# A change to a kernel

A Trainium2 kernel in raw Bass. Each change is traced through the code before it is run; then its result is given, and at the end why.

## The inputs

From the reference program:

~~~python
D_MODEL = 1024
BATCH = 1
SEQ = 512
DEPTH = 2
CTX_LEN = 256
GRID_W = 64
HEAD_DIM = 64
N_HEADS_A = 8
N_KV_A = 2
N_HEADS_B = 8
N_KV_B = 2
WINDOW = 128
BLOCK = 128
D_FF = -(-8 * D_MODEL // (3 * 256)) * 256
ROPE_THETA = 10000.0
NORM_EPS = 1e-6
NEG_INF = -1e30
Q_A = N_HEADS_A * HEAD_DIM
KV_A = N_KV_A * HEAD_DIM
Q_B = N_HEADS_B * HEAD_DIM
KV_B = N_KV_B * HEAD_DIM
IN_SIZES = (Q_A, KV_A, KV_A, Q_B, KV_B, KV_B, D_MODEL, D_MODEL)
IN_COLS = Q_A + 2 * KV_A + Q_B + 2 * KV_B + 2 * D_MODEL
ROPE_BASE = 10000.0
RW_HEADS = 4
RW_HEAD_DIM = 64
RW_DIM = RW_HEADS * RW_HEAD_DIM
RW_DECAY_RANK = 32
RW_A_RANK = 32
RW_V_RANK = 32
RW_GATE_RANK = 64
RW_GN_EPS = 64e-5
RW_IN = 3 * RW_DIM + RW_DECAY_RANK + RW_A_RANK + RW_GATE_RANK
RET_HEADS = 4
RET_HEAD_DIM = 64
RET_DIM = RET_HEADS * RET_HEAD_DIM
RET_CHUNK = 128
RET_IN = 4 * RET_DIM
MLA_HEADS = 8
MLA_NOPE = 64
MLA_ROPE = 32
MLA_V = 64
MLA_Q_RANK = 384
MLA_KV_RANK = 256
MLA_DIM = MLA_HEADS * MLA_V
ATTN_BLOCK = 128
def setup_inputs(seed=0):
    out = dict(first_inputs(seed))
    for name, value in second_inputs(seed + 1).items():
        if name != "x":
            out[name + "_2"] = value
    return out
def setup_inputs(seed=0):
    import zlib
    import numpy as np
    out = dict(_drawn_inputs(seed))
    spreads = {}
    factors = {'b_ada': 2.802,
     'norm1_g': 8.0,
     'norm2_g': 4.044,
     'q_norm_g': 8.0,
     'k_norm_g': 8.0,
     'sink_a': 8.0,
     'rw_w2_2': 3.706,
     'rw_a0_2': 3.879,
     'rw_k_k_2': 3.875,
     'rw_gn_w_2': 2.873,
     'rw_gn_b_2': 8.0,
     'rw_v0_2': 200.0,
     'mla_q_norm_2': 7.486,
     'mla_kv_norm_2': 4.463,
     'rw_v1_2': 8.0,
     'rw_v2_2': 8.0}
    for name, (base, spread) in spreads.items():
        noise = np.random.default_rng([zlib.crc32(name.encode()), seed]).standard_normal(out[name].shape)
        drawn = base * np.exp(spread * noise) if base else spread * noise
        out[name] = jnp.asarray(drawn.astype(out[name].dtype))
    for name, factor in factors.items():
        out[name] = (out[name] * factor).astype(out[name].dtype)
    return out
~~~

## The kernel

This version passes the check below. Parts that the changes do not touch are left out, as marked.

~~~python
from contextlib import ExitStack
import numpy as np
import concourse.bass as bass
from concourse import mybir
F32 = mybir.dt.float32
F32R = mybir.dt.float32r
I32 = mybir.dt.int32
ALU = mybir.AluOpType
ACT = mybir.ActivationFunctionType
AX_X = mybir.AxisListType.X
P = 128
D = 1024
KD = D // P
S = 512
C = 256
T = S + C
DEPTH = 2
HD = 64
HEADS = 8
# ... lines 20 to 22 left out
KF = DFF // P
EPS = 1e-6
NEG = -1e30
# ... lines 26 to 28 left out
SPLIT = 2
ADA_COLS = 256
Z_KA, Z_VA, Z_KB, Z_VB, Z_QA, Z_QB, Z_GA, Z_GB = 0, 1, 2, 3, 4, 8, 12, 20
Z_TILES = 28
# ... lines 33 to 37 left out
Q_RANK, KV_RANK, NOPE, ROPE = 384, 256, 64, 32
# ... lines 39 to 56 left out
    at = 0
# ... lines 58 to 108 left out
    parts = {"final1": columns(a["final_norm_g"]), "final2": columns(a["final_norm_2"])}
# ... lines 110 to 135 left out
    before = i[:, None] < i[None, :]
# ... lines 137 to 147 left out
    before, after = np.where(i[None, :] >= i[:, None], 0.0, NEG), np.where(i[None, :] <= i[:, None], 0.0, NEG)
# ... lines 149 to 159 left out
    row, to = (i % CHUNK)[:, None], np.arange(CHUNK)[None, :]
# ... lines 161 to 179 left out
    at, where, rows = 0, {}, []
# ... lines 181 to 186 left out
    def __init__(self, sem):
        self.sem, self.base = sem, 0
    def at(self, n):
        return self.base + n
class Chain:
    def __init__(self, sem):
        self.sem, self.base, self.step, self.loop = sem, 0, 0, None
    def link(self, engine, ins):
        self.step += 1
        ins.then_inc(self.sem, 1)
        value = self.base + self.step
        engine.wait_ge(self.sem, value if self.loop is None else self.loop + value)
    def enter(self, i, per):
        self.base, self.step = self.base + self.step, 0
# ... lines 201 to 203 left out
        self.base, self.step, self.loop = self.base + times * self.per, 0, None
class Gemm:
    def __init__(self, tiles, body, units, parts, segs):
        self.tiles, self.body, self.units, self.parts, self.segs = tiles, body, units, parts, segs
        self.turns = (tiles - 2) // body if (tiles - 2) // body >= 2 else 0
# ... lines 209 to 219 left out
def build(nc, dram, where, where1, where2, where3, n_units):
    with ExitStack() as ctx:
        counts = []
        def count(name):
            counts.append(Count(ctx.enter_context(nc.semaphore(name))))
            return counts[-1]
# ... lines 226 to 228 left out
        def at(name, shape, offset=None, dt=F32):
            if offset is None:
                offset = place["end"]
                place["end"] += -(-4 * int(np.prod(shape[1:])) // 32) * 32
            return nc.alloc_sbuf_tensor_at(name, shape, dt, offset=offset, align_bytes=32), offset
        ring, _ = at("ring", [P, RING, UNIT])
        xL, _ = at("xL", [P, KD, S])
        xC, _ = at("xC", [P, KD, C])
        hL, h_at = at("hL", [P, KD, S])
        hC, _ = at("hC", [P, KD, C])
        low, _ = at("low", [P, KD * T], h_at, F32R)
        high, high_at = at("high", [P, KD * T], None, F32R)
        arena, arena_at = at("arena", [P, Z_TILES * T])
        arena_r, _ = at("arena_r", [P, Z_TILES * T], arena_at, F32R)
        small, _ = at("small", [P, sum(n for _, n in where.values())])
        const, _ = at("const", [P, sum(n for _, n in where1.values())])
        mod, _ = at("mod", [P, 48, 2])
        gain, _ = at("gain", [P, 2, KD, 2])
        eps, _ = at("eps", [P, 2])
        stat, _ = at("stat", [P, 32])
        neg_sink, _ = at("neg_sink", [P, 8])
        keep, _ = at("keep", [P, SHIFTED])
        decay_end, _ = at("decay_end", [P, 2, S // CHUNK])
        tmp, _ = at("tmp", [P, 2, T])
        work, work_at = at("work", [P, 2, T])
        rstd, _ = at("rstd", [P, 2, T])
        vtok, _ = at("vtok", [P, T // P, 2 * P])
        w_high, _ = at("w_high", [P, SPLIT, UNIT], work_at, F32R)
# ... lines 257 to 262 left out
        high_f, _ = at("high_f", [P, KD * T], high_at)
        low_f, _ = at("low_f", [P, KD * T], h_at)
        inv_rms, _ = at("inv_rms", [P, S], cond_at)
        const3, _ = at("const3", [P, sum(n for _, n in where3.values())], cond_at + 4 * S)
        inverses, _ = at("inverses", [P, 4, 2, 4, CHUNK], scan_at)
        related, _ = at("related", [P, 4, 4, CHUNK], scan_at + 8192)
        end_mix, _ = at("end_mix", [P, 4, 4, 2, CHUNK], scan_at + 12288)
        states, _ = at("states", [P, S // CHUNK, 2, CHUNK], scan_at + 20480)
        early, _ = at("early", [P, 4, 4, CHUNK], h_at)
        reads, _ = at("reads", [P, 4, 4, CHUNK], h_at + 4096)
        start_mix, _ = at("start_mix", [P, 4, 4, 2, CHUNK], h_at + 8192)
# ... lines 274 to 278 left out
        high_ready = count("high_ready")
        low_ready = count("low_ready")
# ... lines 281 to 292 left out
        pool_ready = count("pool_ready")
# ... lines 294 to 299 stand in the diff
            at, _ = where[name]
            return small[:, at + n:at + n + w]
        def con(name):
            at, n = where1[name]
# ... lines 304 to 310 stand in the diff
            def load(u, c, i):
                slot = (first + c) % RING
                src = weights[bass.ds(u, 1)].rearrange("a p c -> (a p) c") if i is not None else weights[u]
                if i is not None or u >= RING:
                    sync.wait_ge(unit_free.sem, u - RING + 1)
                sync.dma_start(ring[:, slot, :], src).then_inc(landed[slot].sem, 16)
# ... lines 317 to 328 left out
        def split_unit(act, dve, v, c, i, turns, w_high=w_high, w_low=w_low, SPLIT=SPLIT):
            slot, place = (stream["split"] + c) % SPLIT, (stream["used"] + c) % RING
            if act:
                wait_unit(act, stream["used"] + c, turns, i)
                if i is not None or stream["split"] + c >= SPLIT:
                    act.wait_ge(split_used.sem, v + (stream["split"] + 1 - SPLIT))
                act.activation(w_high[:, slot, :], ring[:, place, :], ACT.Copy).then_inc(unit_high.sem, 1)
            if dve:
# ... lines 337 to 357 stand in the diff
                if u < g.total + g.beyond and not (t == 0 and j in g.done):
                    split_unit(act, dve, u, u, None, 0)
        def gemm_tensor(pe, g, inner=(), late=None):
            assert not g.turns or (g.body * g.units) % RING == 0
            def emit(t, c, i):
# ... lines 363 to 367 left out
                for p, part in enumerate(g.parts):
                    for n, (unit, kt, k) in enumerate(part):
                        v = g.first + c * g.units + unit
# ... lines 371 to 377 stand in the diff
                        products = [(w, x) for w, x in ((hi_w, 1), (hi_w, 2), (lo_w, 1))]
                        for m, (w, x) in enumerate(products):
# ... lines 380 to 391 left out
        def wait_tile(engine, g, t):
            engine.wait_ge(split_used.sem, t * g.units + (stream["split"] + g.first + g.units))
# ... lines 394 to 420 left out
        K8 = [[(0, k, k) for k in range(KD)]]
        def segments(both):
            return [(0, S), (1, C)] if both else [(0, S)]
        CONST2 = Z_TILES * T - sum(n for _, n in where2.values())
        hiL = high[:, 0:KD * S].rearrange("p (k t) -> p k t", t=S)
        hiC = high[:, KD * S:].rearrange("p (k t) -> p k t", t=C)
        loL = low[:, 0:KD * S].rearrange("p (k t) -> p k t", t=S)
        loC = low[:, KD * S:].rearrange("p (k t) -> p k t", t=C)
        def split_h(both, L, Cc):
            return [[(L[:, k, :], hiL[:, k, :], loL[:, k, :])] +
                    ([(Cc[:, k, :], hiC[:, k, :], loC[:, k, :])] if both else []) for k in range(KD)]
# ... lines 432 to 457 left out
        class Modulation:
            gpsimd = sync = None
            BANK_AT = 7 * BANK
            def __init__(self, l, block0, blocks, when, places=()):
                self.l, self.block0, self.blocks, self.when, self.places = l, block0, blocks, when, places
                self.units = 2 * blocks
                assert len(when) == self.units and blocks <= 16
                self.last = when[-1]
                self.hooks = self.last + 4
# ... lines 467 to 500 left out
            def scalar_parts(self, act, t):
                if t == self.last + 1:
                    act.wait_ge(ada_used.sem, ada_used.at(self.units))
                    act.activation(rows[:, :], ps[:, self.BANK_AT:self.BANK_AT + ADA_COLS], ACT.Copy).then_inc(rows_out.sem, 1)
# ... lines 505 to 508 left out
            def finish_columns(self, dve, groups, sets):
# ... lines 510 to 519 left out
                first = 24 * g + KD
# ... lines 521 to 534 left out
        class ModulationBeside(Modulation):
            def __init__(self, l, block0, blocks, when, halves, after=None):
                super().__init__(l, block0, blocks, when)
                self.halves = halves
                self.sets, self.earlier = (1, after.units) if after else (0, 0)
                assert len(halves) <= 5 and self.earlier % len(halves) == 0
            def landed(self, n):
# ... lines 542 to 548 stand in the diff
                    src = dram["ada"][(self.l * 6 * D // ADA_COLS + self.block0) * 2 + n]
                    for m, half in enumerate(self.halves[n % len(self.halves)]):
                        sync.dma_start(half, src[:, m * 512:m * 512 + 512]).then_inc(self.landed(n).sem, 16)
# ... lines 552 to 571 left out
            def scalar_parts(self, act, i):
                if i == self.last + 1:
# ... lines 574 to 576 left out
                    act.activation(rows[:, :], ps[:, self.BANK_AT:self.BANK_AT + ADA_COLS], ACT.Copy).then_inc(rows_out.sem, 1)
                elif i == self.last + 2:
                    act.wait_ge(groups_in.sem, groups_in.at(self.sets + 1))
                    act.activation(rows[:, 0:64], ps[:, self.BANK_AT + ADA_COLS:self.BANK_AT + ADA_COLS + 64],
                                   ACT.Copy).then_inc(groups_out.sem, 1)
# ... lines 582 to 595 left out
            def _(sync):
                sync.dma_start(small[:, :], dram["small"]).then_inc(params_in.sem, 16)
                sync.dma_start(const[:, :], dram["const1"]).then_inc(params_in.sem, 16)
                sync.dma_start(cond[:, :, :], dram["cond"]).then_inc(params_in.sem, 16)
                sync.dma_start(xL[:, :, :], dram["x"]).then_inc(tokens_in.sem, 16)
                sync.dma_start(xC[:, :, :], dram["ctx"]).then_inc(tokens_in.sem, 16)
                first_mod.sync(sync)
                load_units(sync, RING)
                sync.wait_ge(params_in.sem, 48)
            @block.tensor
            def _(pe):
                pe.wait_ge(left_s.sem, 1)
                for t in range(first_mod.hooks):
                    first_mod.tensor_parts(pe, t)
            @block.vector
            def _(dve):
                dve.memset(eps[:, 0:1], EPS).then_inc(left_v.sem, 1)
                dve.memset(eps[:, 1:2], 64e-5).then_inc(left_v.sem, 1)
                dve.wait_ge(params_in.sem, 48)
                dve.tensor_tensor(col("attn0", 0, KD), col("final1", 0, KD), col("attn0", 0, KD), ALU.mult)
                for t in range(first_mod.hooks):
                    first_mod.vector_parts(dve, t)
            @block.scalar
            def _(act):
                act.wait_ge(params_in.sem, 48)
                act.activation(cond[:, :, :], cond[:, :, :], ACT.Silu).then_inc(left_s.sem, 1)
                act.wait_ge(tokens_in.sem, 32)
                for k in range(KD):
                    squares(act, k, [(0, S, xL), (S, C, xC)])
                for t in range(first_mod.hooks):
                    first_mod.scalar_parts(act, t)
            @block.gpsimd
            def _(pool):
                sum_squares(pool, T)
        first_mod.finish()
        left_v.base, left_s.base, params_in.base = 2, 1, 48
# ... lines 632 to 640 left out
                def _(pe):
                    mean_of_squares(pe, [(0, 0, S)])
                @block.scalar
                def _(act):
                    act.wait_ge(pe_ready.sem, pe_ready.at(1))
                    act.activation(rstd[:, 0, 0:S], bank(0), ACT.Abs_reciprocal_sqrt, bias=eps[:, 0:1]).then_inc(act_ready.sem, 1)
                @block.vector
                def _(dve):
                    dve.wait_ge(act_ready.sem, act_ready.at(1))
                    inverse_root(dve, rstd[:, 0, 0:S], bank(0), EPS, rstd[:, 1, 0:S])
                    for k in range(KD):
                        dve.scalar_tensor_tensor(xL[:, k, :], xL[:, k, :], gain_of(k), rstd[:, 0, 0:S], ALU.mult, ALU.mult)
# ... lines 653 to 657 left out
            def __init__(self, both, gain_of, shift_of=None):
                self.both, self.gain_of, self.shift_of = both, gain_of, shift_of
                self.total = T if both else S
                self.mean = ps[:, 6 * BANK:6 * BANK + self.total]
                self.segs = [(0, S, xL, hL)] + ([(S, C, xC, hC)] if both else [])
# ... lines 663 to 727 left out
            def __init__(self, gain_of, halves, twice=None):
                self.gain_of, self.halves, self.twice = gain_of, halves, twice
            def split(self):
                return [[(xL[:, k, :], *self.halves(k))] for k in range(KD)]
            def high(self, act, k, own):
                act.activation(self.halves(k)[0], xL[:, k, :], ACT.Copy, scale=self.gain_of(k)).then_inc(high_ready.sem, 1)
            def low(self, dve, k, own):
                hi, lo = self.halves(k)
                dve.wait_ge(high_ready.sem, high_ready.at(own + k + 1))
                dve.scalar_tensor_tensor(lo, xL[:, k, :], self.gain_of(k), hi.bitcast(F32), ALU.mult,
                                         ALU.subtract).then_inc(low_ready.sem, 1)
# ... lines 739 to 795 left out
        class FirstFinal:
            sync = scalar = None
            def gpsimd(self, pool):
                pool.wait_ge(vec_ready.sem, vec_ready.at(2))
                for k in range(KD):
                    chain_g.link(pool, pool.tensor_scalar(xL[:, k, :], xL[:, k, :], col("final1", k), None, ALU.mult))
                    pool.tensor_tensor(xL[:, k, :], xL[:, k, :], first_root[:, :], ALU.mult)
# ... lines 803 to 813 stand in the diff
                    first += g.tiles * g.units
# ... lines 815 to 822 left out
            def tensor(self, pe):
# ... lines 824 to 826 left out
                for g in self.gemms:
                    gemm_tensor(pe, g, self.inner, late)
                    finish_gemm(g)
# ... lines 830 to 837 stand in the diff
                        if self.normed and self.normed.late and t == 0 and g.first == 0:
# ... lines 839 to 843 left out
                self.evict.vector_end(dve, self.gemms[-1])
# ... lines 845 to 852 stand in the diff
                        if self.normed and self.normed.late and t == 0 and g.first == 0:
# ... lines 854 to 871 left out
            def advance(self):
# ... lines 873 to 878 left out
                if self.evict not in self.inner:
                    self.evict.finish()
                if self.beside:
# ... lines 882 to 889 stand in the diff
                c.base = base
            stream.update(at_start)
            for stage in stages:
# ... lines 893 to 899 left out
                elif name == "scalar":
                    stage.scalar(engine)
                else:
# ... lines 903 to 919 stand in the diff
                    run(sync, "sync", stages, saved)
                @block.tensor
                def _(pe):
                    run(pe, "tensor", stages, saved)
                @block.vector
                def _(dve):
                    run(dve, "vector", stages, saved)
                @block.scalar
                def _(act):
                    run(act, "scalar", stages, saved)
# ... lines 930 to 935 stand in the diff
                pass
# ... lines 937 to 940 left out
            def sums(self, pool, g):
# ... lines 942 to 944 left out
        class ToZ(Evict):
# ... lines 946 to 949 left out
            def scalar(self, act, g, t, c):
                if g.on_scalar:
                    wait_tile(act, g, t)
                    act.activation(z[:, bass.ds(t + g.z0, 1), S:T].rearrange("p a t -> p (a t)"),
                                   bank(4 * (c % 2) + 1, C), ACT.Copy).then_inc(left_s.sem, 1)
        def input_projection(l, normed):
            gemms = []
# ... lines 957 to 965 left out
        class Heads:
# ... lines 967 to 972 left out
            def __init__(self, l):
                self.l, self.both = l, l == 0
                self.square, self.root, self.part = (z[:, Z_GB + 5 + n, :] for n in range(3))
                self.of_norm, self.of_turn = list(self.normed), list(self.turned)
# ... lines 977 to 1068 left out
            def finish(self):
                for c, n in ((values_turned, 2), (values_out, 2), (sq_out, 5), (mean_in, 5), (mean_read, 5), (root_out, 5), (normed_out, 5),
# ... lines 1071 to 1080 stand in the diff
                return e * 1024 + (i % 2 * BANK if pairs[i]["keys"] <= BANK else 0)
            def clear_of(i):
# ... lines 1083 to 1089 left out
            with nc.Block() as block:
                @block.sync
                def _(sync):
                    for part in beside:
                        part.sync_parts(sync)
                @block.tensor
                def _(pe):
                    def scores(i):
                        pair = pairs[i]
                        for e in range(2):
                            if clear_of(i):
                                pe.wait_ge(exp_out.sem, exp_out.at(2 * (clear_of(i) - 1) + e + 1))
                            if pair["wide"] or e:
# ... lines 1103 to 1107 left out
                                if pair["wide"]:
                                    mm.then_inc(scores_in.sem, 1)
                        if not pair["wide"]:
                            mm.then_inc(scores_in.sem, 2)
                    def turn(j):
                        pair = pairs[j]
# ... lines 1114 to 1120 left out
                                mm = pe.transpose(ps[:, to:to + P], probs[:, j % 3, e, m * P:m * P + P], con("ident"))
                            mm.then_inc(turned_in.sem, 1)
# ... lines 1123 to 1130 stand in the diff
                                mm = pe.matmul(ps[e * HD:e * HD + HD, O_AT:O_AT + P], pair["values"][e][m],
                                               probs[:, j % 3, e, m * P:m * P + P], start=(m == 0 and not beside),
                                               stop=(m == tiles - 1), skip_group_check=bool(beside))
                        mm.then_inc(heads_in.sem, 1)
                    for i in range(n + 2):
# ... lines 1136 to 1139 left out
                        for part in beside:
                            if part.busy(i):
                                pe.wait_ge(heads_out.sem, heads_out.at(max(i - 2, 0) + 1))
# ... lines 1143 to 1146 left out
                def _(dve):
                    def maxima(i):
                        pair = pairs[i]
                        st, keys = stat[:, 8 * (i % 4):8 * (i % 4) + 8], pair["keys"]
                        for e in range(2):
                            dve.wait_ge(scores_in.sem, scores_in.at(2 * i + e + 1))
# ... lines 1153 to 1159 left out
                                dve.tensor_scalar(st[:, 2 + e:3 + e], st[:, e:e + 1], -scale, pair["sink"][e][1],
                                                  ALU.mult, ALU.min).then_inc(max_out.sem, 1)
# ... lines 1162 to 1164 left out
                    def normalize(j):
                        pair, st = pairs[j], stat[:, 8 * (j % 4):8 * (j % 4) + 8]
                        dve.wait_ge(exp_out.sem, exp_out.at(2 * j + 2))
                        if pair["sink"] is not None:
                            dve.wait_ge(sinks_out.sem, sinks_out.at(sinks(j + 1)))
# ... lines 1170 to 1182 left out
                def _(act):
                    def copy(j, e):
                        keys = pairs[j]["keys"]
                        act.wait_ge(turned_in.sem, turned_in.at(2 * j + 2))
                        act.activation(probs[:, j % 3, e, 0:keys], ps[:, turned_at(j, e):turned_at(j, e) + keys],
                                       ACT.Copy).then_inc(turned_out.sem, 1)
                    def exponent(i, e):
                        pair, st = pairs[i], stat[:, 8 * (i % 4):8 * (i % 4) + 8]
                        keys = pair["keys"]
                        act.wait_ge(max_out.sem, max_out.at(2 * i + e + 1))
                        if i >= 3:
                            act.wait_ge(heads_in.sem, heads_in.at(i - 2))
# ... lines 1195 to 1197 left out
                    def sink(i):
                        pair, st = pairs[i], stat[:, 8 * (i % 4):8 * (i % 4) + 8]
                        for e in range(2):
                            ins = act.activation(st[:, 6 + e:7 + e], pair["sink"][e][0], ACT.Exp, bias=st[:, 2 + e:3 + e])
                        ins.then_inc(sinks_out.sem, 1)
                    def heads(j):
                        act.wait_ge(heads_in.sem, heads_in.at(j + 1))
                        return act.activation(pairs[j]["y"], ps[:, O_AT:O_AT + P], ACT.Copy)
                    def clear():
                        return act.activation(ps[:, O_AT:O_AT + P], con("ident"), ACT.Copy, scale=0.0)
                    if beside:
                        clear().then_inc(heads_out.sem, 1)
                    for i in range(n + 2):
# ... lines 1211 to 1215 left out
                        if 0 <= i - 1 < n:
                            copy(i - 1, 0)
# ... lines 1218 to 1235 stand in the diff
            halves = (slice(0, HD), slice(HD, 2 * HD))
            ctx_tiles = [S // P, S // P + 1]
            def v_of(branch, e, tiles):
                return [z[:, (Z_VA, Z_VB)[branch], m * P + e * HD:m * P + e * HD + HD] for m in tiles]
            for pair in range(4):
                sink = [(col(f"sink{l}", pair + 4 * e), neg_sink[:, pair + 4 * e:pair + 4 * e + 1]) for e in range(2)]
                for n in range(S // P):
                    near = [m for m in (n - 1, n) if m >= 0]
                    after = [n + 1] if n + 1 < S // P else []
                    w = len(near) * P
                    scores = [[(z[r, Z_QA + pair, n * P:n * P + P], z[r, Z_KA, near[0] * P:near[0] * P + w], 0, w),
                               (z[r, Z_QA + pair, n * P:n * P + P], z[r, Z_KA, S:T], w, C)] +
                              [(z[r, Z_QA + pair, n * P:n * P + P], z[r, Z_KA, m * P:m * P + P], w + C, P) for m in after]
                              for r in halves]
# ... lines 1250 to 1272 stand in the diff
                    gate = z[:, z0 + t, 0:width]
                    ins = act.activation(gate, gate, ACT.Sigmoid)
# ... lines 1275 to 1277 left out
            def high(self, act, g, k):
                act.wait_ge(left_v.sem, left_v.at(k + 1))
                for src, hi, lo in self.halves(k, len(g.segs) == 2):
                    ins = act.activation(hi, src, ACT.Copy)
                ins.then_inc(high_ready.sem, 1)
# ... lines 1283 to 1289 stand in the diff
            def vector(self, dve, g, t, c):
                wait_tile(dve, g, t)
# ... lines 1292 to 1308 left out
        class Residual(Evict):
            def __init__(self, gate, later=None):
                self.gate, self.later = gate, later
# ... lines 1312 to 1318 stand in the diff
            def vector(self, dve, g, t, c):
                wait_tile(dve, g, t)
                for s, w in g.segs:
                    x = (xL, xC)[s][:, t, :]
                    gate = 1.0 if self.gate is None else mod[:, self.gate + t, s:s + 1]
# ... lines 1324 to 1333 stand in the diff
                else:
                    sum_squares(pool, T if len(g.segs) == 2 else S)
        class Swiglu(Evict):
            third_unit = True
            def __init__(self, halves, after, scaled=False):
                self.halves, self.after, self.scaled = halves, after, scaled
                self.third_unit = after < KF
            def high(self, act, k):
                for src, hi, lo in self.halves[k]:
# ... lines 1343 to 1349 stand in the diff
            def scalar(self, act, g, t, c):
# ... lines 1351 to 1400 left out
            def finish(self):
                if self.scaled:
# ... lines 1403 to 1409 stand in the diff
            g.split, g.on_scalar = split, on_scalar
            return g
        def mlp(both, gate, normed, halves, after, beside=None, later=None):
            gates = gemm(KF, 2, 2, [[(0, k, k) for k in range(KD)], [(1, k, k) for k in range(KD)]], segments(both),
                         normed.split() if normed.late else split_h(both, hL, hC), not normed.late)
            down = gemm(KD, 4, 3, [[(k // 8, k % 8, k) for k in range(KF)]], segments(both), halves)
            return [Stage([gates], Swiglu(halves, after, normed.late), normed, beside),
                    Stage([down], Residual(gate, later))]
# ... lines 1418 to 1425 left out
        class Trig:
            def __init__(self):
                self.pos_i, self.pos_f, self.ang, self.turns, self.part, *self.red = (
                    arena[:, KF * S + n * S:KF * S + (n + 1) * S] for n in range(9))
                assert KF * S + 9 * S <= CONST2
            def sync(self, sync):
                sync.wait_ge(split_used.sem, stream["split"])
# ... lines 1433 to 1463 left out
            def finish(self):
                params_in.base += 48
# ... lines 1466 to 1472 stand in the diff
            spans += [hC[:, 4 * n:4 * n + 4, :].rearrange("p k t -> p (k t)") for n in range(2)]
# ... lines 1474 to 1494 stand in the diff
        v_first = hC[:, 0:4, :].rearrange("p (a b) t -> p a (b t)", a=2)
# ... lines 1496 to 1509 left out
        class Prepare(Evict):
            def __init__(self, l):
                self.l = l
                self.low = low_f[:, 0:2 * UNIT].rearrange("p (u x) -> p u x", u=2)
                self.R, self.K, self.V = (z2[:, n:n + 2, :] for n in (Z2_R, Z2_K, Z2_V))
                self.t0, self.t1 = other[:, 0], other[:, 1]
                self.rank_v = first_root[0:RW_V, :]
            def scalar(self, act, g, t, c):
                if t < SHIFTED:
# ... lines 1519 to 1521 left out
                    act.activation(tmp[:, t % 2, 1:S + 1], z2[:, t, :], ACT.Copy,
                                   scale=col(f"mu{self.l}", t)).then_inc(mixed.sem, 1)
# ... lines 1524 to 1533 left out
            def sync_parts(self, sync, t):
                if t == 0:
                    sync.wait_ge(split_used.sem, stream["split"])
                    first = 0 if self.l == 0 else 1
                    for u in range(1 + (self.l > 0)):
                        sync.dma_start(self.low[:, u, :], dram["low_rank"][first + u]).then_inc(low_rank_in.sem, 16)
            def tensor_parts(self, pe, t):
                l, low = self.l, self.low
# ... lines 1542 to 1709 left out
            def __init__(self, l):
                self.l = l
# ... lines 1712 to 1752 left out
        def rwkv_scan(l):
# ... lines 1754 to 1770 left out
            SOLVED, STEPS, CHAIN_AT = (7, 7, 7, 2), (6, 6, 4, 2), 6 * BANK + 384
# ... lines 1772 to 2078 left out
            def __init__(self, tiles, rows, rot, cos, sin, banks):
                self.tiles, self.rows, self.rot, self.cos, self.sin = tiles, rows, rot, cos, sin
                self.banks = [ps[0:rows, b * BANK:b * BANK + S] for b in banks]
# ... lines 2082 to 2110 left out
        def mixers(l):
# ... lines 2112 to 2116 left out
            QR, ROTATE, QN, KN, VN = (1, 2), (3, 4), range(5, 9), range(9, 13), range(13, 17)
# ... lines 2118 to 2131 left out
            K_TOK, V_TOK, SCORES, SUMS, Y, MEAN = 0, 2, (4, 0), 2, 4, 0
# ... lines 2133 to 2145 left out
            with nc.Block() as block:
                @block.sync
                def _(sync):
                    load_units(sync, u0 + 5 + RING)
# ... lines 2150 to 2324 left out
                def _(dve):
# ... lines 2326 to 2381 left out
                    sums = bank(SUMS, 3 * P).rearrange("p (n j d) -> p n j d", n=3, j=2)
# ... lines 2383 to 2406 left out
            for c, n in ((fin_p, 2), (fin_s, 2), (fin_v, 2), (ret_tok, 3), (ret_k, 1), (ret_vout, 1), (ret_s, 2), (ret_p, 2),
# ... lines 2408 to 2413 stand in the diff
                for n in (0, 3, 1, 2):
                    keys = (n + 1) * P
# ... lines 2416 to 2423 stand in the diff
            return arena_r[:, (KF + k) * S:(KF + k + 1) * S], arena_r[:, (KF + KD + k) * S:(KF + KD + k + 1) * S]
        assert (KF + 2 * KD) * S <= CONST2
        def second_projection(l, normed, beside=None):
# ... lines 2427 to 2432 left out
        for l in range(DEPTH):
            rwkv_scan(l)
            mixers(l)
            mla(l)
# ... lines 2437 to 2444 stand in the diff
            project(stages)
        norm(lambda k: col("final2", k))
        with nc.Block() as block:
            @block.sync
            def _(sync):
                sync.dma_start(dram["out"], xL[:, :, :]).then_inc(out_sent.sem, 16)
                sync.wait_ge(out_sent.sem, 16)
# ... lines 2452 to 2458 left out
    parts = constants2()
# ... lines 2460 to 2470 left out
def program(nc, arrays, where, where1, where2, where3):
    dram = {name: nc.dram_tensor(f"in_{name}", v.shape, mybir.dt.from_np(v.dtype), kind="ExternalInput").ap()
            for name, v in arrays.items()}
    dram["out"] = nc.dram_tensor("out_0", [P, KD, S], F32, kind="ExternalOutput").ap()
# ... lines 2475 to 2483 left out
~~~

## The check

Each version is built for the chip and then run in the instruction-level simulator with its race detector on. The run must end, and the outputs must be finite and agree with the reference within bounds. A version can fail by a data race, a semaphore race, a deadlock, NaN or inf, wrong values, a read of memory that it has not written, or a refusal by the build. The simulator fills memory that was never written with NaN and refuses most reads of bytes that still belong to an earlier tile.

## Change 1, to the kernel above

~~~diff
--- before.py
+++ after.py
@@ -294,6 +294,7 @@
         act_second = count("act_second")
         chain_v, chain_s, chain_g = chain("chain_v"), chain("chain_s"), chain("chain_g")
         z = arena[:, :].rearrange("p (n t) -> p n t", t=T)
+        z_r = arena_r[:, :].rearrange("p (n t) -> p n t", t=T)
         hidL = arena[:, 0:KF * S].rearrange("p (n t) -> p n t", t=S)
         hidC = arena[:, KF * S:KF * T].rearrange("p (n t) -> p n t", t=C)
         def col(name, n=0, w=1):
@@ -304,7 +305,7 @@
             return const[:, at:at + n]
         def bank(n, w=BANK):
             return ps[:, n * BANK:n * BANK + w]
-        stream = {"used": 0, "sent": 0, "split": 0}
+        stream = {"used": 0, "sent": 0, "split": 0, "ready": False}
         def load_units(sync, upto):
             first, upto = stream["sent"], min(upto, n_units)
             weights = dram["weights"]
@@ -337,21 +338,6 @@
                 dve.wait_ge(unit_high.sem, v + (stream["split"] + 1))
                 dve.tensor_tensor(w_low[:, slot, :], ring[:, place, :], w_high[:, slot, :].bitcast(F32),
                                   ALU.subtract).then_inc(unit_free.sem, 1)
-        def split_first(act, dve, gemms):
-            tiles = gemms[0].split
-            for k, parts in enumerate(tiles):
-                if k in (0, 4):
-                    split_unit(act, dve, k // 4, k // 4, None, 0)
-                for src, hi, lo in parts:
-                    if act:
-                        ins = act.activation(hi, src, ACT.Copy)
-                if act:
-                    ins.then_inc(high_ready.sem, 1)
-                if dve:
-                    dve.wait_ge(high_ready.sem, high_ready.at(k + 1))
-                    for src, hi, lo in parts:
-                        ins = dve.tensor_tensor(lo, src, hi.bitcast(F32), ALU.subtract)
-                    ins.then_inc(low_ready.sem, 1)
         def split_ahead(act, dve, g, t):
             for j in range(2, 2 + g.units):
                 u = g.first + t * g.units + j
@@ -371,7 +357,7 @@
                         if v not in seen:
                             seen.add(v)
                             pe.wait_ge(unit_free.sem, t * g.units + (stream["used"] + g.first + unit + 1))
-                        if c == 0 and g.first == 0:
+                        if c == 0 and g.first == 0 and not g.made:
                             pe.wait_ge(low_ready.sem, low_ready.at(k + 1))
                         slot = (stream["split"] + v) % SPLIT
                         hi_w, lo_w = (w[:, slot, kt * P:kt * P + P] for w in (w_high, w_low))
@@ -542,7 +528,7 @@
                 return ada_landed[n % len(self.halves)]
             def sync_parts(self, sync):
                 if self.sets:
-                    sync.wait_ge(scores_in.sem, scores_in.at(64))
+                    sync.wait_ge(heads_in.sem, heads_in.at(32))
                 for n in range(self.units):
                     if self.earlier + n >= len(self.halves):
                         sync.wait_ge(ada_used.sem, ada_used.at(max(self.earlier, self.earlier + n - len(self.halves) + 1)))
@@ -803,11 +789,13 @@
             def finish(self):
                 pass
         class Stage:
-            def __init__(self, gemms, evict, normed=None, beside=None, inner=(), split_here=False):
+            def __init__(self, gemms, evict, normed=None, beside=None, inner=(), made=False):
                 self.gemms, self.evict, self.normed, self.beside, self.inner = gemms, evict, normed, beside, inner
-                self.split_here = split_here
+                self.made = made
                 self.total = sum(g.tiles * g.units for g in gemms)
                 self.first = self.last = False
+                for g in gemms:
+                    g.made, g.own = made, 0 if made else len(g.split)
                 first = 0
                 for g in gemms:
                     g.first, g.total, g.turns = first, self.total, 0
@@ -830,8 +818,9 @@
             def vector(self, dve):
                 if self.normed and not self.normed.late:
                     self.normed.vector(dve, self.gemms, self.first)
-                elif self.split_here:
-                    split_first(None, dve, self.gemms)
+                elif self.made and not stream["ready"]:
+                    for u in range(2):
+                        split_unit(None, dve, u, u, None, 0)
                 for g in self.gemms:
                     for t in range(g.tiles):
                         split_ahead(None, dve, g, t)
@@ -845,8 +834,9 @@
             def scalar(self, act):
                 if self.normed and not self.normed.late:
                     self.normed.scalar(act, self.gemms, self.first)
-                elif self.split_here:
-                    split_first(act, None, self.gemms)
+                elif self.made and not stream["ready"]:
+                    for u in range(2):
+                        split_unit(act, None, u, u, None, 0)
                 for g in self.gemms:
                     for t in range(g.tiles):
                         split_ahead(act, None, g, t)
@@ -882,8 +872,8 @@
                     self.beside.finish()
                 stream["used"] += self.total
                 stream["split"] += self.total
-                high_ready.base += len(self.gemms[0].split)
-                low_ready.base += len(self.gemms[0].split)
+                high_ready.base += self.gemms[0].own
+                low_ready.base += self.gemms[0].own
         def run(engine, name, stages, saved):
             bases, at_start = saved
             for c, base in zip(counts, bases):
@@ -903,17 +893,17 @@
                     stage.gpsimd(engine)
                 left_v.base, left_s.base = here
                 stage.advance()
-        def project(stages):
+        def project(stages, ahead=False):
             stages[0].first = stages[-1].last = True
             for stage in stages:
                 for g in stage.gemms:
-                    g.beyond, g.done = (0 if stage.last else 2), ()
+                    g.beyond, g.done = (0 if stage.last and not ahead else 2), ()
                 if stage.normed:
                     stage.normed.first = stage.first
             for stage, after in zip(stages, stages[1:]):
                 if stage.evict.third_unit:
                     after.gemms[0].done = (2,)
-            saved = [c.base for c in counts], {"used": stream["used"], "split": stream["split"]}
+            saved = [c.base for c in counts], dict(stream)
             with nc.Block() as block:
                 @block.sync
                 def _(sync):
@@ -930,6 +920,7 @@
                 @block.gpsimd
                 def _(pool):
                     run(pool, "gpsimd", stages, saved)
+            stream["ready"] = ahead
         class Evict:
             third_unit, gpsimd = False, None
             def scalar(self, act, g, t, c):
@@ -1071,10 +1062,10 @@
                              (turn_in, 10), (turn_sin, 10), (turn_out, 10)):
                     c.base += n
         scores_in, max_out, exp_out, probs_out = (count(n) for n in ("scores_in", "max_out", "exp_out", "probs_out"))
-        sinks_out = count("sinks_out")
+        sinks_out, heads_copied = count("sinks_out"), count("heads_copied")
         turned_in, turned_out, heads_in, heads_out = (count(n) for n in ("turned_in", "turned_out", "heads_in", "heads_out"))
         probs = at("probs", [P, 3, 2, T], high_at)[0]
-        def attention(pairs, scale, beside=()):
+        def attention(pairs, scale, beside=(), more=()):
             n = len(pairs)
             T_AT, O_AT = 2048, 3584 + 384
             def scores_at(i, e):
@@ -1123,8 +1114,10 @@
                     def values(j):
                         pair = pairs[j]
                         pe.wait_ge(turned_out.sem, turned_out.at(2 * j + 2))
-                        if j or beside:
-                            pe.wait_ge(heads_out.sem, heads_out.at(j + bool(beside)))
+                        if beside:
+                            pe.wait_ge(heads_out.sem, heads_out.at(j + 1))
+                        elif j:
+                            pe.wait_ge(heads_copied.sem, heads_copied.at(j))
                         tiles = pair["keys"] // P
                         for m in range(tiles):
                             for e in range(2):
@@ -1218,18 +1211,29 @@
                             copy(i - 1, 1)
                         if i >= 2:
                             ins = heads(i - 2)
+                            ins.then_inc(heads_copied.sem, 1)
                             for part in beside:
                                 part.scalar_parts(act, i)
+                            act.wait_ge(heads_copied.sem, heads_copied.at(i - 1))
                             if beside:
-                                chain_s.link(act, ins)
-                                ins = clear()
-                            ins.then_inc(heads_out.sem, 1)
+                                clear().then_inc(heads_out.sem, 1)
+                @block.gpsimd
+                def _(pool):
+                    def split(y, hi):
+                        chain_g.link(pool, pool.tensor_copy(hi, y))
+                        pool.tensor_tensor(y.bitcast(F32R), y, hi.bitcast(F32), ALU.subtract)
+                    for y, hi in more:
+                        split(y, hi)
+                    for j, pair in enumerate(pairs):
+                        pool.wait_ge(heads_copied.sem, heads_copied.at(j + 1))
+                        split(pair["y"], pair["hi"])
             for part in beside:
                 part.finish()
+            heads_copied.base += n
             heads_out.base += bool(beside)
             sinks_out.base += sinks(n)
             for c, m in ((scores_in, 2), (max_out, 2), (exp_out, 2), (probs_out, 2), (turned_in, 2), (turned_out, 2),
-                         (heads_in, 1), (heads_out, 1)):
+                         (heads_in, 1), (heads_out, int(bool(beside)))):
                 c.base += m * n
         def pairs1(l):
             pairs, own = [], []
@@ -1250,23 +1254,25 @@
                     keys = w + C + len(after) * P
                     first = 0 if n else P
                     pairs.append({"scores": scores, "mask": con("mask_band")[:, first:first + keys], "keys": keys,
-                                  "wide": False, "sink": sink, "y": hL[:, pair, n * P:n * P + P],
+                                  "wide": False, "sink": sink, "y": hL[:, pair, n * P:n * P + P], "hi": z_r[:, Z_QA + pair, n * P:n * P + P],
                                   "values": [v_of(0, e, near + ctx_tiles + after) for e in range(2)]})
                     pairs.append({"scores": [[(z[r, Z_QB + pair, n * P:n * P + P], z[r, Z_KB, 0:S], 0, S),
                                               (z[r, Z_QB + pair, n * P:n * P + P], z[r, Z_KB, S:T], S, C)] for r in halves],
                                   "mask": None, "keys": T, "wide": False, "sink": None, "y": hL[:, 4 + pair, n * P:n * P + P],
+                                  "hi": z_r[:, Z_QB + pair, n * P:n * P + P],
                                   "values": [v_of(1, e, range(T // P)) for e in range(2)]})
                 for n in range(C // P if l == 0 else 0):
                     for branch, (zq, zk) in enumerate(((Z_QA, Z_KA), (Z_QB, Z_KB))):
                         own.append({"scores": [[(z[r, zq + pair, S + n * P:S + n * P + P], z[r, zk, S:T], 0, C)] for r in halves],
                                     "mask": None, "keys": C, "wide": False, "sink": sink if branch == 0 else None,
                                     "y": hC[:, 4 * branch + pair, n * P:n * P + P],
+                                    "hi": z_r[:, zq + pair, S + n * P:S + n * P + P],
                                     "values": [v_of(branch, e, ctx_tiles) for e in range(2)]})
             return pairs + own
         class Merge(Evict):
             def halves(self, k, both):
-                parts = [(z[:, Z_GA + k, 0:S], z_r[:, k, 0:S], z_r[:, Z_GA + k, 0:S])]
-                return parts + ([(z[:, Z_GA + k, S:T], z_r[:, k, S:T], z_r[:, Z_GA + k, S:T])] if both else [])
+                parts = [(z[:, Z_GA + k, 0:S], hiL[:, k, :], z_r[:, Z_GA + k, 0:S])]
+                return parts + ([(z[:, Z_GA + k, S:T], hiC[:, k, :], z_r[:, Z_GA + k, S:T])] if both else [])
             def scalar(self, act, g, t, c):
                 width = S + C * (len(g.segs) - 1)
                 for z0 in (Z_GA, Z_GB):
@@ -1283,7 +1289,7 @@
             def scalar_end(self, act, g):
                 self.high(act, g, KD - 1)
             def low(self, dve, g, k):
-                dve.wait_ge(high_ready.sem, high_ready.at(len(g.split) + k + 1))
+                dve.wait_ge(high_ready.sem, high_ready.at(g.own + k + 1))
                 for src, hi, lo in self.halves(k, len(g.segs) == 2):
                     ins = dve.tensor_tensor(lo, src, hi.bitcast(F32), ALU.subtract)
                 ins.then_inc(low_ready.sem, 1)
@@ -1312,7 +1318,7 @@
             def scalar(self, act, g, t, c):
                 act.wait_ge(left_v.sem, left_v.at(t + 1))
                 if self.later:
-                    self.later.high(act, t, len(g.split))
+                    self.later.high(act, t, g.own)
                     self.later.squares(act, t)
                 else:
                     squares(act, t, stream_segs(len(g.segs) == 2))
@@ -1324,10 +1330,10 @@
                     ins = dve.scalar_tensor_tensor(x, bank(4 * (c % 2) + s, w), gate, x, ALU.mult, ALU.add)
                 ins.then_inc(left_v.sem, 1)
                 if self.later and t:
-                    self.later.low(dve, t - 1, len(g.split))
+                    self.later.low(dve, t - 1, g.own)
             def vector_end(self, dve, g):
                 if self.later:
-                    self.later.low(dve, KD - 1, len(g.split))
+                    self.later.low(dve, KD - 1, g.own)
             def sums(self, pool, g):
                 if self.later:
                     self.later.sum_squares(pool)
@@ -1343,7 +1349,7 @@
                     ins = act.activation(hi, src, ACT.Copy)
                 ins.then_inc(high_ready.sem, 1)
             def low(self, dve, g, k):
-                dve.wait_ge(high_ready.sem, high_ready.at(len(g.split) + k + 1))
+                dve.wait_ge(high_ready.sem, high_ready.at(g.own + k + 1))
                 for src, hi, lo in self.halves[k]:
                     ins = dve.tensor_tensor(lo, src, hi.bitcast(F32), ALU.subtract)
                 ins.then_inc(low_ready.sem, 1)
@@ -1403,7 +1409,6 @@
                     for c in (gate_scaled, silu_out, hidden_out):
                         c.base += KF
         gate_scaled, silu_out, hidden_out = (count(n) for n in ("gate_scaled", "silu_out", "hidden_out"))
-        z_r = arena_r[:, :].rearrange("p (n t) -> p n t", t=T)
         first_root = arena[:, 21 * S:22 * S]
         def gemm(tiles, body, units, parts, segs, split, on_scalar=False):
             g = Gemm(tiles, body, units, parts, segs)
@@ -1466,7 +1471,7 @@
                 trig_in.base += 4
         def first_projection(l):
             return input_projection(l, Norm(True, lambda k, s: gain[:, 0, k, s:s + 1], lambda k, s: mod[:, k, s:s + 1]))
-        project([first_projection(0)])
+        project([first_projection(0)], True)
         for l in range(DEPTH):
             both = l == 0
             spans = [high_f[:, 6 * T:], *(tmp[:, :, :].rearrange("p a t -> p (a t)")[:, n:n + UNIT] for n in (0,))]
@@ -1474,21 +1479,22 @@
             places = [(m[:, 0:512], m[:, 512:1024]) for m in spans]
             if both:
                 rest = ModulationBeside(l, 8, 16, [1 + n for n in range(32)], places)
-                queries = [(z[:, Z_QA + n, 0:S], z[:, Z_QA + n + 1, 0:S]) for n in range(0, 8, 2)]
-                ahead = ModulationBeside(1, 0, 8, [36 + n * 12 // 16 for n in range(16)], queries, rest)
+                again = places[0:2] + [(z[:, n, 0:S], z[:, n + 1, 0:S]) for n in (Z_KA, Z_KB)]
+                ahead = ModulationBeside(1, 0, 8, [36 + n * 12 // 16 for n in range(16)], again, rest)
                 attention(pairs1(l), HD ** -0.5, [rest, ahead])
             else:
                 attention(pairs1(l), HD ** -0.5, [ModulationBeside(l, 8, 16, [1 + n * 28 // 32 for n in range(32)], places)])
             sums = Merge()
             merge = gemm(KD, 4, 1, [[(0, k, k) for k in range(4)], [(0, 4 + k, 4 + k) for k in range(4)]],
-                         segments(both), split_h(both, hL, hC))
+                         segments(both), [[(None, z_r[:, Z_QA + k, 0:S], loL[:, k, :])] +
+                                          ([(None, z_r[:, Z_QA + k, S:T], loC[:, k, :])] if both else []) for k in range(KD)])
             out = gemm(KD, 4, 1, K8, segments(both), [sums.halves(k, both) for k in range(KD)])
             out.z0 = 0
-            chain1 = [Stage([merge], sums, split_here=True), Stage([out], Residual(16))]
+            chain1 = [Stage([merge], sums, made=True), Stage([out], Residual(16))]
             normed = Norm(both, lambda k, s: gain[:, 1, k, s:s + 1], lambda k, s: mod[:, 24 + k, s:s + 1])
             halves, after = split_hidden("both" if both else "context")
             if both:
-                project(chain1 + mlp(both, 40, normed, halves, after) + [first_projection(1)])
+                project(chain1 + mlp(both, 40, normed, halves, after) + [first_projection(1)], True)
         Z2 = Z2_TILES * S
         assert KF * S <= CONST2 and Z2 + 6 * 2 * S <= CONST2
         z2 = arena[:, 0:Z2].rearrange("p (n t) -> p n t", t=S)
@@ -2408,6 +2414,7 @@
                          (ret_kv, 1), (ret_r, 1), (ret_q, 1), (ret_y, 1), (ret_end, 2), (up_in, 17 - len(last)),
                          (up_out_v, len(by_v)), (up_out_s, len(by_s)), (rope_cos, 2), (keys_rotated, 1)):
                 c.base += n
+        z2_r = arena_r[:, 0:Z2].rearrange("p (n t) -> p n t", t=S)
         def mla(l):
             pairs = []
             for h in range(0, HEADS, 2):
@@ -2416,8 +2423,9 @@
                     pairs.append({"scores": [[(q_m[h + e][:, n * P:n * P + P], k_m[:, h + e, 0:keys], 0, keys)] for e in range(2)],
                                   "mask": con("mask_band")[:, 5 * P - keys:5 * P], "keys": keys, "wide": True, "sink": None,
                                   "values": [[v_m[:, m, (h + e) * HD:(h + e) * HD + HD] for m in range(n + 1)] for e in range(2)],
-                                  "y": hL[:, 4 + h // 2, n * P:n * P + P]})
-            attention(pairs, (NOPE + ROPE) ** -0.5)
+                                  "y": hL[:, 4 + h // 2, n * P:n * P + P],
+                                  "hi": z2_r[:, h, n * P:n * P + P]})
+            attention(pairs, (NOPE + ROPE) ** -0.5, more=[(hL[:, k, :], z2_r[:, HEADS + k, :]) for k in range(4)])
         def late_norm(name, l, halves):
             return LateNorm(lambda k: col(f"{name}{l}", k), halves)
         def spare(k):
@@ -2437,8 +2445,8 @@
             inner_norm = late_norm("ffn", l, spare)
             next_norm = late_norm("attn", l + 1, spare) if l + 1 < DEPTH else None
             halves, after = split_hidden("alone")
-            stages = [Stage([gemm(KD, 4, 1, K8, segments(False), split_h(False, hL, hC))], Residual(None, inner_norm),
-                            split_here=True)]
+            operand = [[(None, z2_r[:, HEADS + k if k < 4 else 2 * (k - 4), :], loL[:, k, :])] for k in range(KD)]
+            stages = [Stage([gemm(KD, 4, 1, K8, segments(False), operand)], Residual(None, inner_norm), made=True)]
             stages += mlp(False, None, inner_norm, halves, after, None, next_norm)
             if next_norm:
                 stages.append(second_projection(l + 1, next_norm))
~~~

### Trace

Step 1. Inventory, in diff order.
- `z_r` moves earlier and stays the same F32R view of the arena.
- `stream` gains the key `"ready"`.
- `split_first` is removed. It split activations on ACT/DVE through `high_ready`/`low_ready`.
- `gemm_tensor` skips the `low_ready` wait when `g.made`.
- `ModulationBeside.sync_parts` waits on `heads_in.at(32)` instead of `scores_in.at(64)`.
- `Stage` takes `made` and sets `g.own`. Vector and scalar split units 0 and 1 only if not `stream["ready"]`.
- `advance` moves the `high_ready`/`low_ready` bases by `own`.
- `project(stages, ahead)` lets the last stage split two units beyond it. `saved` becomes `dict(stream)`, and `ready` is set at the end.
- `attention` gains the semaphore `heads_copied`, the list `more`, and a Pool block that splits `y` into `hi` and an in-place low part.
- Pairs gain `hi` in the query tiles. `Merge` puts its hi in `hiL`/`hiC`. `Merge`, `Residual` and `Swiglu` use `g.own`.
- The projects that end in `first_projection` call `project(..., True)`. `again` replaces `queries`. The merge and mla operands name the `z_r`/`z2_r` halves.

Step 2. Does PE read the Pool halves without order? The merge operand is `z_r[:, Z_QA + k, 0:S]` with `loL[:, k, :]`. `low` sits at `h_at` like `hL`, and `hC` follows directly, so `y.bitcast(F32R)` in `hL[:, k]` is `loL[:, k]`. k=0..3 are branch A (tiles 4..7), and k=4..7 are Z_QB (8..11), which equals Z_QA+k. The Pool block belongs to the attention block and the gemm stands in a later one. The two Pool instructions are joined by `chain_g.link`. Both operands are in SBUF, legal for GpSimd.

Step 3. Can `hi` overwrite a query still to be read? Pair j's query block is read only by `scores(j)`. Pool waits `heads_copied.at(j+1)`. ACT increments that after `heads_in.at(j+1)`, the last matmul of `values(j)`, later on PE than `scores(j)`; the tensor page says matmuls complete in program order. At j=0, j=20 and j=47 the blocks are distinct. Ordered.

Step 4. Semaphores around the copy. At i=2 `heads(0)` raises `heads_copied` to base+1, and ACT waits `at(1)`. At i=49 the value is base+48 and ACT waits `at(48)`. With `beside`, the initial clear gives `heads_out` 1, each clear adds one, and PE waits `at(j+1)`. The base advances 1+48. Without it, PE waits `heads_copied.at(j)`, `heads_out` is never incremented, and its base moves by 0. These agree.

Step 5. New destinations for `ahead`. Four places remain: two from `places`, z tiles 0/1 and z tiles 2/3, columns 0:S. The old list also had four, and 32 % 4 = 0. Pairs 0..31 are the latent ones; the 16 own pairs read only K columns S:T and value tiles 4 and 5, also at S and above. `heads_in.at(32)` follows the last latent value read. It is reached at PE iteration 33, while the first use is hook 36, so no cycle. `places[0]` starts at `6*T` of `high_f`, beyond `probs`' 6T.

Step 6. `Merge` now writes `hiL`. The merge gemm no longer reads `hiL`, and `probs` is dead. The next writer of `high` is the Norm after `out`, which needs statistics of all eight residual tiles, hence all of `out`'s matmuls. `squares`' destination is left out.

Step 7. `own`. For a made gemm it is 0; `Merge.low` waits `high_ready.at(0+k+1)`, which matches `high` from k=0. `advance` adds 0, so `out`'s PE waits `low_ready.at(k+1)` from the same base. Consistent, as is `later.high(act, t, g.own)` in mla.

Step 8. Units split ahead. `beyond`=2 makes the last stage split units total and total+1 into `w_high`/`w_low`; advancing `split` by total makes them c=0 and 1 of the next project, as between ordinary stages. `w_high` overlays `work` and part of `rstd`. Printed attention lines write `probs`, `stat`, PSUM, `y` and `hi`, none of them in `work` or `rstd`. Some modulation scratch is left out, so that part stays open.

Step 9. What does `dict(stream)` save? Before, `saved` held `{"used", "split"}`; now it also holds `"sent"` and `"ready"`. `run` executes `stream.update(at_start)` at the start of every engine's pass. `load_units` begins with `first, upto = stream["sent"], min(upto, n_units)`, so `"sent"` must be advanced as loads are issued. The assignment itself is in left-out lines, but the printed users only make sense with it: startup calls `load_units(sync, RING)` and mixers `load_units(sync, u0 + 5 + RING)`, each continuing from `sent`. In `project` the sync body is just `run(sync, "sync", ...)`, so its loads are issued inside `run`.

Step 10. By hand for the first project. At the save, `sent` = RING. The sync pass loads RING, RING+1, ... past the 28-tile projection and advances `sent`. The tensor pass then runs `stream.update(at_start)` and puts `sent` back to RING. Vector, scalar and gpsimd do the same, and nothing in the printed end of `project` restores it. With the old two-key dict `sent` survived.

Step 11. The next project (merge). `load_units` starts with u=RING again. `sync.wait_ge(unit_free.sem, u - RING + 1)` asks for 1, long met. The DMA writes `ring[:, slot, :]` with an old unit while that slot holds a prefetched one or is being read by `act.activation(w_high..., ring[:, place, :], ...)` and DVE's subtraction. ACT's wait on `landed[slot]` counts the new unit's ordinal, already met by the earlier prefetch, so it does not cover the reload. Neither side waits for the other: a write and a read of the same ring bytes without order. Units RING to 31 are sent again, each with a wait already met, so the middle and last of these trips behave alike. Extra +16s on `landed` also let later waits pass early, and the split weights would be stale.

Step 12. Could this hang instead? The waits ask for no larger values than proper ones and the increments only grow in number, so nothing stops.

Step 13. Remaining: mla `hi` in z2 tiles 0,2,4,6 matches operand `2 * (k - 4)`, and `more` fills tiles 8..11 matching `HEADS + k`. Where `q_m`, `k_m`, `v_m` lie is left out.

Step 14. Weighing. The attention split and the bases hold on the printed lines. The restored `"sent"` is the fault: from the second project the ring is reloaded under its readers. The unordered ring access is expected to be reported first; the duplicated `landed` increments (a semaphore race) and wrong values rank behind it. The reservation is the unseen place where `sent` is set. Forecast: a data race on `ring`.

Verdict before the run: it fails with a data race (chance of passing: 17 in 100).

### Result

The version read memory that it had not written, or went out of bounds.

~~~text
RuntimeError: Attempt to read data for sbuf tensor low_54 (id: 11) accessed memory that's potentially conflicting with
  - hL_52 (line 233, 
~~~

## Trying a fix

The message, cut after `hL_52 (line 233,`, reports a read through `low_54` (id 11) of bytes that conflict with `hL_52`; 52 and line 233 belong to `hL`. Both tensors start at `h_at`. ACT copies heads into `pair["y"]`, and Pool then writes the low part to `y.bitcast(F32R)`. A bitcast changes the dtype, not the tensor, so `hL` still owns the bytes. The made gemm reads them through `loL`. Step 2 took equal addresses for enough; the removed `split_first` wrote through `loL`. The new Pool write set it off. Pool must write the `loL`/`loC` view, for `more`, latent, context and mla pairs alike. Changing the operand to bitcasts of `hL` would leave the other users of `low` apart. Separately, steps 9 to 11 name `dict(stream)`, which likely rewinds `"sent"`; the two saved keys return.

~~~diff
--- before.py
+++ after.py
@@ -904,5 +904,5 @@
                 if stage.evict.third_unit:
                     after.gemms[0].done = (2,)
-            saved = [c.base for c in counts], dict(stream)
+            saved = [c.base for c in counts], {"used": stream["used"], "split": stream["split"]}
             with nc.Block() as block:
                 @block.sync
@@ -1220,12 +1220,12 @@
                 @block.gpsimd
                 def _(pool):
-                    def split(y, hi):
+                    def split(y, hi, lo):
                         chain_g.link(pool, pool.tensor_copy(hi, y))
-                        pool.tensor_tensor(y.bitcast(F32R), y, hi.bitcast(F32), ALU.subtract)
-                    for y, hi in more:
-                        split(y, hi)
+                        pool.tensor_tensor(lo, y, hi.bitcast(F32), ALU.subtract)
+                    for y, hi, lo in more:
+                        split(y, hi, lo)
                     for j, pair in enumerate(pairs):
                         pool.wait_ge(heads_copied.sem, heads_copied.at(j + 1))
-                        split(pair["y"], pair["hi"])
+                        split(pair["y"], pair["hi"], pair["lo"])
             for part in beside:
                 part.finish()
@@ -1256,4 +1256,5 @@
                     pairs.append({"scores": scores, "mask": con("mask_band")[:, first:first + keys], "keys": keys,
                                   "wide": False, "sink": sink, "y": hL[:, pair, n * P:n * P + P], "hi": z_r[:, Z_QA + pair, n * P:n * P + P],
+                                  "lo": loL[:, pair, n * P:n * P + P],
                                   "values": [v_of(0, e, near + ctx_tiles + after) for e in range(2)]})
                     pairs.append({"scores": [[(z[r, Z_QB + pair, n * P:n * P + P], z[r, Z_KB, 0:S], 0, S),
@@ -1261,4 +1262,5 @@
                                   "mask": None, "keys": T, "wide": False, "sink": None, "y": hL[:, 4 + pair, n * P:n * P + P],
                                   "hi": z_r[:, Z_QB + pair, n * P:n * P + P],
+                                  "lo": loL[:, 4 + pair, n * P:n * P + P],
                                   "values": [v_of(1, e, range(T // P)) for e in range(2)]})
                 for n in range(C // P if l == 0 else 0):
@@ -1268,4 +1270,5 @@
                                     "y": hC[:, 4 * branch + pair, n * P:n * P + P],
                                     "hi": z_r[:, zq + pair, S + n * P:S + n * P + P],
+                                    "lo": loC[:, 4 * branch + pair, n * P:n * P + P],
                                     "values": [v_of(branch, e, ctx_tiles) for e in range(2)]})
             return pairs + own
@@ -2425,6 +2428,7 @@
                                   "values": [[v_m[:, m, (h + e) * HD:(h + e) * HD + HD] for m in range(n + 1)] for e in range(2)],
                                   "y": hL[:, 4 + h // 2, n * P:n * P + P],
-                                  "hi": z2_r[:, h, n * P:n * P + P]})
-            attention(pairs, (NOPE + ROPE) ** -0.5, more=[(hL[:, k, :], z2_r[:, HEADS + k, :]) for k in range(4)])
+                                  "hi": z2_r[:, h, n * P:n * P + P],
+                                  "lo": loL[:, 4 + h // 2, n * P:n * P + P]})
+            attention(pairs, (NOPE + ROPE) ** -0.5, more=[(hL[:, k, :], z2_r[:, HEADS + k, :], loL[:, k, :]) for k in range(4)])
         def late_norm(name, l, halves):
             return LateNorm(lambda k: col(f"{name}{l}", k), halves)
~~~

Every low half is now written through `low`, the tensor the made gemms read, at the same addresses and in the same order, so ownership matches. No wait, count or byte of space changes. `"sent"` again survives the engine passes, and `"ready"` changes only after them. What may still show lies in left-out lines: a scratch tile over the units split ahead, `z2_r` tiles that overlap `k_m` or `v_m`, or a count. A pass is likelier than not. Chance of passing: 77 in 100.

The patched version passed the check.

The run confirms the write through `low`. This part of the patch only quiets the check: the same instruction writes the same values to the same addresses under another name. It adds no order and gives up no overlap. It was not run on a chip. The `dict(stream)` edit rests on a guess at the left-out lines that set `"sent"`, and no run tested it alone. If the guess is right, that edit changes which units are sent and the waits before them, so "No wait, count or byte of space changes" holds for the renamed writes only. "Every low half" in the forecast is too wide: it holds for Pool's halves, but `Merge` puts its own in `z_r[:, Z_GA + k, 0:S]`.

## Why change 1 failed

What decides the case is ownership: bytes belong to the tensor that wrote them last, and most reads under the name of another tensor at the same offset are refused, as this one was. This rests on the message and on the check's statement about an earlier tile. Before the change, `dve.tensor_tensor(lo, src, hi.bitcast(F32), ALU.subtract)` in `split_first` renamed the bytes as it wrote them. On a chip the two names give one address, with the same values and order (not run).

On a chip. Only the checker objects to this; by the code and the pages no harm to the result on a chip follows (not run).

The trace in hindsight. Step 2 went wrong. It reasoned that `y.bitcast(F32R)` in `hL[:, k]` "is `loL[:, k]`" and never asked under which name the bytes were written. `low, _ = at("low", [P, KD * T], h_at, F32R)` beside `hL, h_at = at("hL", [P, KD, S])` shows two allocations, and the ownership rule stands in the check. Together they were enough before the run.

Steps 9 to 11 found something separate: `dict(stream)` also restores `"sent"` on every engine's pass. The printed code points to the reload this would cause, though the line that sets `"sent"` is left out. The failing run did not report it. The patched version changed that line and the tensor name together, so its pass does not show whether a race on `ring` was there.

Step 14 ranked that race first because step 2 had closed the name mismatch. Its statement that the attention split holds on the printed lines repeats that error, and its forecast of a data race on `ring` is not what the run reported.

To carry over. When a change computes in place through a bitcast and a later reader uses an overlaid tensor at the same offset, check that the last write names the tensor the reader names, because this simulator tracks ownership by tensor as well as by address.
